# A change to a kernel

A Trainium2 kernel in raw Bass. Each change is traced through the code before it is run; then its result is given, and at the end why.

## The inputs

From the reference program:

~~~python
D_MODEL = 1024
BATCH = 1
SEQ = 512
DEPTH = 2
GRID_W = 64
Q_BLOCK = 128
ROPE_THETA = 10000.0
EPS = 1e-6
GQA_HEADS = 8
GQA_KV_HEADS = 2
GQA_GROUP = GQA_HEADS // GQA_KV_HEADS
GQA_HEAD_DIM = 64
GQA_WIDTH = GQA_HEADS * GQA_HEAD_DIM
GQA_KV_WIDTH = GQA_KV_HEADS * GQA_HEAD_DIM
MLA_HEADS = 8
MLA_Q_RANK = 256
MLA_KV_RANK = 128
MLA_NOPE_DIM = 64
MLA_ROPE_DIM = 32
MLA_V_DIM = 64
MLA_QK_DIM = MLA_NOPE_DIM + MLA_ROPE_DIM
MLA_WIDTH = MLA_HEADS * MLA_V_DIM
MIX_WIDTH = GQA_WIDTH + MLA_WIDTH
IN_SIZES = (GQA_WIDTH, GQA_KV_WIDTH, GQA_KV_WIDTH, MLA_Q_RANK, MLA_KV_RANK + MLA_ROPE_DIM)
IN_WIDTH = sum(IN_SIZES)
IN_OFFSETS = tuple(int(v) for v in np.cumsum(IN_SIZES)[:-1])
MEM_TOKENS = 256
MEM_HEADS = 4
MEM_HEAD_DIM = 128
MEM_WIDTH = MEM_HEADS * MEM_HEAD_DIM
N_EXPERTS = 16
EXPERT_FF = 512
EC_CAPACITY_FACTOR = 2
CHUNK = 64
D_MIX = D_MODEL
A_WIDTH = D_MIX // 4
A_HEADS = 4
A_HEAD_DIM = A_WIDTH // A_HEADS
A_BLOCK = 128
POOL_WINDOWS = (2, 4, 8, 16)
def setup_inputs(seed=0):
    out = dict(first_inputs(seed))
    for name, value in second_inputs(seed + 1).items():
        if name != "x":
            out[name + "_2"] = value
    return out
def setup_inputs(seed=0):
    import zlib
    import numpy as np
    out = dict(_drawn_inputs(seed))
    spreads = {}
    factors = {'ln_mem': 7.04, 'ln_mem_kv': 4.555, 'a_vnorm_g_2': 4.468, 'conv_b_2': 2.714}
    for name, (base, spread) in spreads.items():
        noise = np.random.default_rng([zlib.crc32(name.encode()), seed]).standard_normal(out[name].shape)
        drawn = base * np.exp(spread * noise) if base else spread * noise
        out[name] = __import__('jax').numpy.asarray(drawn.astype(out[name].dtype))
    for name, factor in factors.items():
        out[name] = (out[name] * factor).astype(out[name].dtype)
    return out
~~~

## The kernel

This version passes the check below. Parts that the changes do not touch are left out, as marked.

~~~python
from contextlib import ExitStack
import concourse.bass as bass
from concourse import mybir
F32 = mybir.dt.float32
F32R = mybir.dt.float32r
ALU = mybir.AluOpType
ACT = mybir.ActivationFunctionType
AX = mybir.AxisListType
EPS = 1e-6
KB = 1024
NT = 4
D = 1024
# ... lines 13 to 31 left out
B0 = 16512
OX, OH, OA, OST, OWH, OWL, OT, OC = (k * KB for k in (0, 16, 48, 136, 160, 172, 184, 196))
class Signal:
    def __init__(self, sem, step=1):
        self.sem, self.step, self.n, self.val, self.strict = sem, step, 0, {}, False
    def mark(self, *keys):
        self.n += self.step
        for k in keys:
            self.val[k] = self.n
        return self.sem, self.step
    def point(self, *key):
        self.val[key] = self.n
    def at(self, *key):
        assert not self.strict or key in self.val, key
        return self.sem, self.val.get(key, 0)
    def free(self, b, n):
        return self.sem, self.val.get(("free", b, n), 0)
class Queue:
    def __init__(self, eng):
        self.eng, self.seen = eng, {}
    def wait_ge(self, sem, value):
        if self.seen.get(id(sem), 0) < value:
            self.eng.wait_ge(sem, value)
            self.seen[id(sem)] = value
class Dry:
    def same(self, *a, **k):
        return self
    matmul = transpose = activation = tensor_tensor = tensor_scalar = scalar_tensor_tensor = same
    tensor_copy = tensor_reduce = reciprocal = max = match_replace = tensor_tensor_scan = same
    memset = dma_start = indirect_dma_start = wait_ge = then_inc = same
SEQ = dict(mix=(4, 0, 1, 2, 3, 5, 6, 7), mem=(0, 1, 2, 3))
POS = {kind: {p: i for i, p in enumerate(seq)} for kind, seq in SEQ.items()}
# ... lines 64 to 70 stand in the diff
OSQ_SUM = {3: (0, 3), 6: (4, 6), 7: (7, None)}
def place(i):
    if N1 <= i < N1 + 3:
        return NS + i - N1
    return i if i < N1 else (i - 3) % NS
class Order:
    def __init__(self):
        self.steps, self.later, self.last = [], [], []
        self.banks = [dict(i=i, held=False, since=0, n=0) for i in range(8)]
        self.turn = 0
        self.cur = self.loaded = self.split = 0
        self.limit = NCH
        self.rel = set()
        self.held = None
        self.sbank = {}
        self.rb = []
    def do(self, *step):
        self.steps.append(step)
    def take(self):
        b = min((b for b in self.banks if not b["held"]), key=lambda b: b["since"])
        b["held"] = True
        b["n"] += 1
        return b["i"], b["n"] - 1
    def drop(self, u):
        b = self.banks[u[0]]
        assert b["held"] and b["n"] - 1 == u[1]
        self.turn += 1
        b["held"], b["since"] = False, self.turn
    def tick(self):
        now, self.later = self.later, []
        for f in now:
            f()
# ... lines 103 to 108 left out
    def load(self, after=None):
# ... lines 110 to 168 left out
    def tm(self, src, K, ntile, out, before={}):
# ... lines 170 to 187 left out
    def om(self, src, K, h, out, before={}):
# ... lines 189 to 215 left out
    def scale(self, ns, between=lambda: None):
# ... lines 217 to 228 left out
    def head(self, ns, s, scaled=True):
        two = [(self.chunk(), self.take()) for _ in range(2)]
# ... lines 231 to 242 left out
        self.scale(ns, third)
# ... lines 244 to 247 left out
    def spread(self, l, tile, then):
# ... lines 249 to 255 left out
        def rows():
            rb, past = self.rb.pop(0)
            self.do("rows", l, tile, rb, past)
# ... lines 259 to 264 left out
        self.later.append(rows)
# ... lines 266 to 341 left out
    def mixer(self, l):
# ... lines 343 to 351 left out
            self.do("proj", l, tile, u, i)
            self.drop(u)
        def lat(name, tiles):
            def st1():
                u = self.take()
                self.do("stat", l, name, u)
                self.drop(u)
                def fin(b2):
                    self.do("lat", l, name, b2)
                    self.drop(b2)
                self.spread(l, name, fin)
            self.later.append(st1)
        proj("c0")
        proj("c1")
        i, u = self.chunk(), self.take()
        self.do("kraw", l, i, u)
        self.rel.add(i)
        lat("cq", ("c0", "c1"))
        proj("ckv")
        self.do("kscale", l, u)
        self.drop(u)
        self.later.append(lambda: lat("ck", ("ckv",)))
        def head_tile(tile):
            proj(tile)
            self.tick()
            def st1():
                u = self.take()
                self.do("stat", l, tile, u)
                self.drop(u)
                def st2(b2):
                    self.do("head_norm", l, tile, b2)
                    self.drop(b2)
# ... lines 384 to 389 stand in the diff
                    else:
                        self.later.append(st3)
                self.spread(l, tile, st2)
            self.later.append(st1)
        head_tile("k")
        u = self.take()
        self.do("ksum", l, u)
        self.do("krope", l, u)
        self.drop(u)
        for t in ("q0", "q1", "q2", "q3"):
            head_tile(t)
        i, u = self.fm(s, ns)
        self.do("vT", l, u, i)
        self.drop(u)
        self.do("point", "hdone", l)
        self.do("mk_rope", l, 0)
        self.tick()
        def turn_v():
            u = self.take()
            self.do("turn_v", l, u)
            self.drop(u)
        self.later.append(turn_v)
        i0, i1 = self.chunk(1), self.chunk(1)
        for h in range(8):
            u = self.take()
            self.do("mq", l, h, u, i0, i1)
            self.drop(u)
            if h in (1, 4, 7):
                self.tick()
        self.rel |= {i0, i1}
        i = self.chunk(0)
        for p in range(4):
            u = self.take()
            self.do("mk", l, p, u, i)
            self.drop(u)
        self.tick()
        for p in range(1, 4):
            self.do("mk_rope", l, p)
        for m in range(NT):
            u = self.take()
            self.do("vm", l, m, u, i)
            self.drop(u)
        self.rel.add(i)
        self.do("point", "latent", l)
        def between(n):
            j, r = divmod(n - 1, 8)
# ... lines 436 to 446 stand in the diff
                self.do("whi_half", l, self.split, halves[n])
            if n - 1 in halves:
                self.half_split(l, halves[n - 1])
        halves = {42: 0, 46: 1, 50: 0, 54: 1}
        self.attention("mix", l, 8, 2, 512, between)
        self.do("point", "attended", l)
        self.do("mem_load", l)
        def rows():
            self.tick()
            self.do("mem_rows", l)
        self.om(("y", l), 8, 0, self.residual(3 * l + 1), {(0, 1): self.tick, 1: self.tick, (1, 2): rows, 3: self.flush})
        self.om(("y", l), 8, 1, self.residual(3 * l + 1),
                {c: lambda c=c: self.feat(("memkv", l), 2, 4 * c - 4) for c in (1, 2)})
    def memory(self, l):
        self.do("point", "memory", l)
        self.do("early", l)
        self.limit = self.cur + (17 - NK1 if l else 17)
        ns = 3 * l + 1
        def key(j):
            i, u = self.fm(("memkv", l), None, 256)
            self.do("mem_k", l, j, u, i)
            self.drop(u)
        def nstat():
            u = self.take()
            self.do("nstat", ns, u)
            self.drop(u)
        def nturn():
            u = self.take()
            self.do("nturn", ns, u, 0)
            self.drop(u)
        def keys():
# ... lines 478 to 481 left out
        else:
            key(0)
            key(1)
            self.scale(ns, keys)
# ... lines 486 to 945 left out
def f(ap):
    return ap.bitcast(F32)
class Layout:
    def __init__(self, nc, ps, dram):
        self.ps, self.dram = ps, dram
        n = [0]
        def at(name, off, shape, dt=F32):
            n[0] += 1
            return nc.alloc_sbuf_tensor_at(f"{name}_{n[0]}", shape, dt, offset=B0 + off)
# ... lines 955 to 970 left out
        self.st = at("st", oc, [128, 256])
# ... lines 972 to 996 left out
        self.one = c0[:, C_ONE:C_ONE + 1]
# ... lines 998 to 1003 left out
        self.qs = [A(f"qs{i}", (16 + 2 * i if i < 4 else 2 * i) * KB, [128, 512], F32R) for i in range(8)]
        self.kh = [A(f"kh{i}", (4, 24)[i] * KB, [128, 512], F32R) for i in range(2)]
        self.kl = [A(f"kl{i}", (6, 26)[i] * KB, [128, 512], F32R) for i in range(2)]
# ... lines 1007 to 1014 left out
        self.raw = [at(f"raw{i}", o, [128, 512]) for i, o in enumerate(slot[:3] + [OA, OA + 2 * KB])]
        self.sq = [at(f"sq{i}", o + 2 * KB, [128, 512]) for i, o in enumerate(slot)]
        self.osq = [self.raw[0], self.sq[0], self.raw[1], self.sq[1]]
# ... lines 1018 to 1102 left out
        for l in range(2):
            for s in ("mix", "mem", "moe", "mix2", "ffn"):
                self.acts[s, l] = h8
            self.acts["y2", l] = [(h[:, :], lo[:, :]) for h, lo in zip(self.y2h, self.y2l)]
            self.acts["mo", l] = acts_of(self.moh, self.mol, 4)
            self.acts["memkv", l] = acts_of(self.mTh, self.mTl, 8)
            self.acts["y", l] = acts_of(self.ygh, self.ygl, 4) + acts_of(self.y1h, self.y1l, 4)
            self.acts["inner", l] = acts_of(self.inh, self.inl, 22)
    def pair(self, kind, l, p, h):
        if kind == "mem":
            return [(self.qT[:, p, :], self.kT[:, p, :])], lambda kt: self.mV[:, kt, 128 * p:128 * p + 128]
        if p < 4:
            q, j = self.qs[2 * p + h], p // 2
            return [(q, self.kh[j][:, :]), (q, self.kl[j][:, :])], lambda kt: self.vg[:, kt, 64 * j:64 * j + 64]
        j = 2 * (p - 4) + h
        return [(self.mq[:, j, :], self.mk[:, j, :])], lambda kt: self.vm[:, kt, 64 * j:64 * j + 64]
    def expert(self, l, i):
        wg, wu, wd = self.dram["wg"], self.dram["wu"], self.dram["wd"]
        if i < 16:
            j, r = 0, i
        elif i < 184:
            j, r = divmod(i - 16, 24)
            j += r < 16
        if i >= 160:
            j, r = (6, i - 144) if i < 168 else (7, i - 168)
        if r < 16:
            kc, s, e = r // 4, r // 2 % 2, r % 2
            return (wg, wu)[s][l, 2 * j + e, kc * 256:(kc + 1) * 256, :].rearrange("(p k) n -> p (k n)", p=128)
        k, e = divmod(r - 16, 2)
        return wd[l, 2 * j + e, k * 128:(k + 1) * 128, :]
SLOT = dict(c0=0, c1=1, ckv=2, k=3, q0=4, q1=0, q2=1, q3=2)
STAT = dict(cq=(("c0", "c1"), 16, 1, 1.0 / 256), ck=(("ckv",), 20, 1, 1.0 / 128), k=(("k",), 24, 2, 1.0 / 64))
# ... lines 1135 to 1141 stand in the diff
VEC0 = {"mix": "ln_mix", "memkv": "ln_mem_kv", "mem": "ln_mem", "moe": "ln_ffn"}
SRC = {0: ("mix", 0), 1: ("mem", 0), 2: ("moe", 0), 3: ("mix", 1), 4: ("mem", 1), 5: ("moe", 1), 6: ("mix2", 0),
       7: ("ffn", 0), 8: ("mix2", 1), 9: ("ffn", 1)}
ROWS = {ns: 8 if ns == 6 else 0 for ns in range(10)}
def gain(M, s, l, k):
    if (s, l) == ("mix2", 0):
        return M.lng1[:, k:k + 1]
    if s in VEC0:
        c = l * NV1 + V1[VEC0[s]][0] + k
    else:
        c = 2 * NV1 + l * NV2 + V2[{"mix2": "norm1", "ffn": "norm2"}[s]][0] + k
    return M.vecs[:, c:c + 1]
def vec1(M, l, n, k=0):
    c = l * NV1 + V1[n][0] + k
    return M.vecs[:, c:c + 1]
def vec2(M, l, n, k=0):
    c = 2 * NV1 + l * NV2 + V2[n][0] + k
    return M.vecs[:, c:c + 1]
def all_before(q, S, *point):
    q.wait_ge(*S.pe.at("point", *point))
    q.wait_ge(*S.act.at("point", *point))
    q.wait_ge(*S.dve.at("point", *point))
    q.wait_ge(*S.pool.at("point", *point))
def pe_program(eng, S, M, steps):
    q, pe = Queue(eng), eng
    def claim(u):
        b, n = u
        if n:
            q.wait_ge(*S.act.free(b, n - 1))
            q.wait_ge(*S.dve.free(b, n - 1))
        return M.ps[b]
    def warm(o, n):
# ... lines 1174 to 1184 left out
    for name, *a in steps:
# ... lines 1186 to 1244 left out
        elif name == "nturn":
# ... lines 1246 to 1253 left out
            for m in range(NT):
                t = pe.transpose(o[:, m * 128:(m + 1) * 128], M.st[:, c + m:c + m + 1].to_broadcast([128, 128]), M.ident)
# ... lines 1256 to 1333 left out
        elif name == "stat":
            l, tile, u = a
            tiles, col, n, mul = STAT[tile]
            o = claim(u)
            for m in range(NT):
                for i, x in enumerate(tiles):
                    q.wait_ge(*S.act.at("proj", l, x))
                    t = pe.matmul(o[:, m * n:(m + 1) * n], M.sq[SLOT[x]][:, m * 128:(m + 1) * 128],
                                  M.one if n == 1 else M.b64, start=i == 0, stop=i == len(tiles) - 1)
            t.then_inc(*S.pe.mark(("stat", l, tile)))
        elif name == "turned":
# ... lines 1345 to 1348 left out
            else:
                q.wait_ge(*(S.act if tile in HEADS else S.dve).at("rows", l, tile))
                r = M.tmp[4 + rb] if rb < 2 else M.t2[2]
            for m in range(NT):
                c = COL[tile][0] + m
                x = M.st[:, c:c + 1].to_broadcast([128, 128]) if rb is None else r[:, m * 128:(m + 1) * 128]
# ... lines 1355 to 1398 left out
        elif name == "scores":
# ... lines 1400 to 1405 left out
            if p < 4:
                q.wait_ge(*S.dup[p // 2].at("dup", l))
                q.wait_ge(*S.pool.at("heads", l, f"q{p}", h))
# ... lines 1409 to 1691 left out
def act_program(eng, S, M, steps):
# ... lines 1693 to 1695 left out
    for name, *a in steps:
# ... lines 1697 to 1703 left out
        elif name == "x_sq":
            m, = a
            q.wait_ge(*S.x_in[m].at("x_in"))
            ac.activation(M.xsq[:, m, :], M.xn[:, m, :], ACT.Square, scale=1.0 / 32.0,
# ... lines 1708 to 1713 left out
        elif name == "prep":
# ... lines 1715 to 1717 left out
            if src[0] != "moe":
                q.wait_ge(*S.vec.at("vec"))
                copy(M.acts[src][k][0], M.x[:, k, :], ("hi", src, k), scale=gain(M, *src, k))
# ... lines 1721 to 1745 left out
        elif name == "feat":
# ... lines 1747 to 1751 left out
            for k, u in enumerate(us, k0):
                q.wait_ge(*S.pe.at("feat", s, l, k))
                copy(M.acts[s, l][k][0][:, 0:N], M.ps[u[0]][:, 0:N], ("hi", (s, l), k), scale=gain(M, s, l, k))
                if l == 0:
                    q.wait_ge(*S.pe.at("osum", l, 7))
                    q.wait_ge(*S.dve.at("y", l, 0, 3))
                    copy(M.mT1[:, k, :], M.ps[u[0]][:, 0:N], ("feat_ahead", k), scale=gain(M, s, 1, k))
        elif name == "close":
# ... lines 1760 to 1762 left out
            ac.activation(b[:, :], M.xt[:, m, h * 512:(h + 1) * 512], ACT.Square, scale=1.0 / 32.0,
                          accum_out=M.st[:, 4 * h + m:4 * h + m + 1]).then_inc(
                *S.act.mark(("ss", 10, m, h), ("free",) + u))
        elif name == "final":
            m, = a
            q.wait_ge(*S.pool.at("scale", 10, m))
            q.wait_ge(*S.dve.at("closed", m))
            q.wait_ge(*S.pe.at("point", "closing", m))
            copy(M.xn[:, m, 0:512], M.xt[:, m, 0:512], ("final", m), scale=M.st[:, 8 + m:9 + m])
        elif name == "xt":
            m, half, u = a
            q.wait_ge(*S.pe.at("xt", m, half))
            copy(M.xt[:, m, half * 512:half * 512 + 512], M.ps[u[0]][:, :], ("xt", m, half), ("free",) + u)
        elif name == "proj":
            l, tile, u, i = a
            s = SLOT[tile]
            q.wait_ge(*S.dve.at("rs", i))
            past = {"q1": "cq", "q2": "cq", "q3": "ck"}.get(tile)
            if past:
                q.wait_ge(*S.dve.at("lat", l, past))
                q.wait_ge(*S.pe.at("stat", l, past))
            copy(M.raw[s][:, :], M.ps[u[0]][:, :], ("raw", l, tile))
            copy(M.sq[s][:, :], M.ps[u[0]][:, :], ("proj", l, tile), ("free",) + u, f=ACT.Square)
        elif name == "lat":
            l, t, u = a
            for i, tile in enumerate(STAT[t][0]):
                q.wait_ge(*S.dve.at("lat", l, t, i))
                hi = (M.cqh if t == "cq" else M.ckh)[:, i, :]
                copy(hi, M.tmp[i][:, :], ("hi", (t, l), i))
        elif name == "krope":
            l = a[0]
            q.wait_ge(*S.dve.at("krope", l))
            copy(M.krope[96:128, :], M.krope[64:96, :], ("krope", l))
        elif name == "rows":
            l, tile, rb, past = a
            if tile not in HEADS:
                continue
            col, n = COL[tile]
            q.wait_ge(*S.pool.at("pow", l, tile))
# ... lines 1802 to 1808 stand in the diff
                continue
            q.wait_ge(*S.dve.at("head_rot", l, tile))
            r = slice(64 * g, 64 * g + 64)
            if tile == "k":
                copy(M.kh[g][r, :], M.raw[SLOT[tile]][r, :], ("kh", l, g), scale=64 ** -0.5)
            else:
                copy(M.qs[2 * int(tile[1]) + g][r, :], M.raw[SLOT[tile]][r, :], ("qh", l, tile, g), ("heads", l, tile, g))
        elif name == "vT":
            l, u, i = a
            q.wait_ge(*S.dve.at("rs", i))
            copy(M.PT["mix"][0][:, 0, :], M.ps[u[0]][:, :], ("vT", l), ("free",) + u)
        elif name == "turn_v":
            l, u = a
            q.wait_ge(*S.pe.at("turn_v", l))
            copy(M.vg[:, :, :], M.ps[u[0]][:, :].rearrange("p (m v) -> p m v", m=4), ("vg", l), ("free",) + u)
        elif name == "mq":
            l, h, u, i0, i1 = a
            q.wait_ge(*S.pe.at("mq", l, h))
            copy(M.mq[0:64, h, :], M.ps[u[0]][0:64, :], ("mq", l, h), ("free",) + u, scale=96 ** -0.5)
        elif name == "mk":
            l, p, u, i = a
            q.wait_ge(*S.pe.at("mk", l, p))
            copy(M.mk[0:64, 2 * p, :], M.ps[u[0]][0:64, :], ("mk", l, p), ("free",) + u)
        elif name == "vm":
            l, m, u, i = a
            q.wait_ge(*S.pe.at("vm", l, m))
            for t in ("k", "q0"):
                q.wait_ge(*S.dve.at("head_rot", l, t))
            copy(M.vm[:, m, :], M.ps[u[0]][:, :], ("vm", l, m), ("free",) + u)
        elif name == "scores":
            kind, l, n, u = a
            i, r = divmod(n, NHEAD[kind] * NT)
# ... lines 1841 to 1854 left out
            PT = M.PT[kind]
            if n % 4 in DVE_TURN:
                continue
            q.wait_ge(*S.pe.at("turn_p", kind, l, n))
            if g >= len(PT):
                q.wait_ge(*S.pe.at("values", kind, l, SEQ[kind][(g - len(PT)) // NHEAD[kind]]))
            elif kind == "mix" and g == 2:
                q.wait_ge(*S.pe.at("point", "latent", l))
                q.wait_ge(*S.pool.at("point", "latent", l))
                for m in range(4):
                    q.wait_ge(*S.mk[m].at("mk", l))
            copy(PT[g % len(PT)][:, :, qt * 128:(qt + 1) * 128],
                 M.ps[u[0]][:, 0:NKEY[kind]].rearrange("p (k q) -> p k q", k=KT), ("PT", kind, l, n), ("free",) + u)
        elif name == "mscores":
            l, d, u = a
            c = 64 + 8 * (d % 4)
            q.wait_ge(*S.dve.at("mng", l, d))
            if d > 1:
                q.wait_ge(*S.pe.at("mturn", l, d - 2))
            for i in range(2):
                copy(M.Pr["mem"][d % 2][:, i, :], M.ps[u[0]][:, i * 256:(i + 1) * 256], ("mexp", l, d), ("free",) + u,
                     f=ACT.Exp, bias=M.st[:, c + i:c + 1 + i],
                     accum_out=M.st[:, c + 4 + i:c + 5 + i])
        elif name == "mturn":
            l, d, u = a
            p, qd = divmod(d, 2)
            q.wait_ge(*S.pe.at("mturn", l, d))
            if p > 2:
                q.wait_ge(*S.pe.at("values", "mem", l, p - 3))
            copy(M.PT["mem"][p % 3][:, :, qd * 256:(qd + 1) * 256], M.ps[u[0]][:, :].rearrange("p (k q) -> p k q", k=2),
                 ("PT", "mem", l, d), ("free",) + u)
        elif name == "att_copy":
# ... lines 1887 to 1893 stand in the diff
            kind, l, p, u = a
            if kind == "mem":
                q.wait_ge(*S.pe.at("values", kind, l, p))
                q.wait_ge(*S.pe.at("point", "memory", l))
                copy(M.moh[:, p, :], M.ps[u[0]][:, :], ("hi", ("mo", l), p))
                continue
            if p == 7:
                q.wait_ge(*S.dve.at("oT", l, p))
                q.wait_ge(*S.pool.at("osq_add", l, OSQ_PAST[p]))
                copy(M.osq[OSQ[p]][:, :], M.oT[:, POS["mix"][p], :], ("osq", l, p), f=ACT.Square)
        elif name == "orow":
            l, g, u = a
            if g == 0:
                q.wait_ge(*S.pe.at("turned", l, "o0"))
                q.wait_ge(*S.pool.at("heads", l, "q3"))
                copy(M.raw[2][:, :], M.ps[u[0]][:, :], ("orow", l), ("free",) + u)
        elif name == "y":
            l, g, j, u = a
            q.wait_ge(*S.dve.at("y", l, g, j))
            q.wait_ge(*S.pe.at("point", "latent", l))
            q.wait_ge(*S.pe.at("values", "mix", l, 4 * g + 3))
            copy((M.y1h if g else M.ygh)[:, j, :], M.tmp[j % 2][:, :], ("hi", ("y", l), 4 * g + j))
        elif name == "mem_rows":
            l, = a
            for m in range(2):
                q.wait_ge(*S.mem_in[m].at("mem", l))
                ac.activation(M.mj[:, m, :], M.mx[:, m, :], ACT.Square, scale=1.0 / 32.0,
                              accum_out=M.st[:, 12 + m:13 + m]).then_inc(*S.act.mark(("mj", l, m)))
        elif name == "mem_k":
            l, j, u, i = a
            q.wait_ge(*S.pe.at("fm", i))
            all_before(q, S, "memory", l)
# ... lines 1926 to 1930 left out
        elif name == "mem_q":
            l, j, u, i = a
            q.wait_ge(*S.dve.at("rs", i))
            copy(M.qT[:, j, :], M.ps[u[0]][:, :], ("mem_q", l, j), ("free",) + u, scale=128 ** -0.5)
# ... lines 1935 to 1965 left out
        elif name == "gx":
# ... lines 1967 to 1969 left out
            for k, u in enumerate(us):
                q.wait_ge(*S.pe.at("gx", l, k))
                copy(M.xin[:, k, :], M.ps[u[0]][:, 0:128], ("gx", l, k), ("free",) + u,
                     scale=M.gperm[:, 8 * l + k:8 * l + k + 1])
        elif name == "xT":
# ... lines 1975 to 1979 left out
            for i in range(2 if j == 0 and h == 0 else 0, 4):
                k = 4 * h + i
                copy(M.xin[:, k, :], M.ps[u[0]][:, i * 128:(i + 1) * 128],
                     *((("xin", l, j, h), ("free",) + u) if i == 3 else ()), scale=M.gperm[:, 8 * l + k:8 * l + k + 1])
        elif name == "act":
# ... lines 1985 to 1989 left out
            copy(M.th[:, :], M.ps[G[0]][:, :], ("th", l, j), f=ACT.Tanh, scale=M.st[:, 168 + j:169 + j])
# ... lines 1991 to 1998 left out
        elif name == "yout":
# ... lines 2000 to 2004 left out
            copy(M.Yh[:, h * 512:(h + 1) * 512], M.ps[u[0]][:, :], ("Yh", l, j, h),
                 scale=M.st[:, 160 + j:161 + j])
# ... lines 2007 to 2020 left out
        elif name == "blend":
            l, j, u = a
            q.wait_ge(*S.pe.at("blend", l, j))
            copy(M.xb[j][:, 16:528], M.ps[u[0]][:, :], ("blend", l, j), ("free",) + u, scale=vec2(M, l, "b_scale", j))
        elif name == "V2":
# ... lines 2026 to 2028 left out
            copy(M.V[:, m, :], M.ps[u[0]][:, :], ("V2", l, m), ("free",) + u, scale=M.st[:, c:c + 1])
# ... lines 2030 to 2061 left out
        elif name == "silu_g":
            l, j, u, i = a
            q.wait_ge(*S.dve.at("rs", i))
            copy(M.g[:, j, :], M.ps[u[0]][:, :], ("tanh_g", l, j), f=ACT.Tanh, scale=0.5)
# ... lines 2066 to 2071 left out
        elif name == "conv":
# ... lines 2073 to 2080 left out
            copy(M.t3[s + c][:, :], M.ps[u[0]][:, :], ("conv", l, j, c), f=ACT.Identity, bias=vec2(M, l, "conv_b", t),
                 scale=vec2(M, l, "conv_w", 88 + t))
        elif name == "taps":
            l, j, c, u = a
            if c == 0:
                s = 3 * (j % 2)
                q.wait_ge(*S.dve.at("conv", l, j, 0))
                copy(M.t3[s + 2][:, :], M.t3[s][:, :], ("tanh_f", l, j), f=ACT.Tanh, scale=0.5)
# ... lines 2089 to 2092 left out
def pool_program(eng, S, M, steps):
    q, gp = Queue(eng), eng
    def after_own():
        if S.pool.n:
            q.wait_ge(S.pool.sem, S.pool.n)
    def power(o, n, *keys):
        after_own()
        gp.tensor_tensor(o, o, M.mhalf[:, 0:n], ALU.pow).then_inc(*S.pool.mark(*keys))
    q.wait_ge(*S.c0.at("c0"))
    q.wait_ge(*S.vec.at("vec"))
    for name, *a in steps:
        if name == "point":
            S.pool.point("point", *a)
        elif name == "closed":
# ... lines 2107 to 2110 left out
            gp.tensor_scalar(o, o, EPS, None, ALU.add).then_inc(*S.pool.mark(("closed", m)))
        elif name == "final":
            m, = a
            q.wait_ge(*S.dve.at("ss", 10, m))
            power(M.st[:, 8 + m:9 + m], 1, ("scale", 10, m))
        elif name == "prep":
            ns, k = a
            if ns in (0, 6) or k == 0 or k == 7 and SRC[ns][0] == "moe":
                continue
            q.wait_ge(*S.act.at("nsq", ns, k))
            if k == 1:
                q.wait_ge(*S.act.at("nsq", ns, 0))
            after_own()
            gp.tensor_tensor(M.nacc[:, :], (M.nsq[0] if k == 1 else M.nacc)[:, :], M.nsq[k % 2][:, :], ALU.add).then_inc(
                *S.pool.mark(("nacc", ns, k)))
        elif name == "nstat0":
            q.wait_ge(*S.dve.at("nstat", 0))
            power(M.st[:, 0:4], 4, ("npow", 0))
        elif name == "nstat":
            ns, u = a
            q.wait_ge(*S.dve.at("nstat", ns))
            power(M.st[:, 0:4], 4, ("npow", ns))
        elif name == "nstat6":
            for part, c in ((0, 0), (1, 4)):
                q.wait_ge(*S.dve.at("nstat6", part))
                power(M.st[:, c:c + 4], 4, ("npow6", part))
        elif name == "stat":
            l, tile, u = a
            q.wait_ge(*S.dve.at("stat", l, tile))
            col, n = COL[tile]
            power(M.st[:, col:col + NT * n], NT * n, ("pow", l, tile))
        elif name == "att_out":
            kind, l, p, u = a
            if kind == "mem" or p == 7:
                continue
            q.wait_ge(*S.dve.at("oT", l, p))
            after_own()
            o = M.oT[:, POS["mix"][p], :]
            gp.tensor_tensor(M.osq[OSQ[p]][:, :], o, o, ALU.mult).then_inc(*S.pool.mark(("osq", l, p)))
# ... lines 2150 to 2160 stand in the diff
            after_own()
            x = M.osq[OSQ[OSQ_ADD[p]]][:, :]
            gp.tensor_tensor(x, x, M.osq[OSQ[p]][:, :], ALU.add).then_inc(*S.pool.mark(("osq_add", l, p)))
        elif name == "oscale":
            l, g, u = a
            q.wait_ge(*S.dve.at("oscale", l, g))
            power(M.st[:, 16 + 4 * g:20 + 4 * g], 4, ("pow", l, "o%d" % g))
        elif name == "head_rot":
            l, tile = a
            q.wait_ge(*S.dve.at("head_norm", l, tile))
            q.wait_ge(*S.rope.at("rope", l))
# ... lines 2172 to 2177 stand in the diff
            l, g, j, u = a
            if g == 0:
                q.wait_ge(*S.act.at("hi", ("y", l), j))
                after_own()
                gp.tensor_tensor(M.ygl[:, j, :], M.tmp[j % 2][:, :], f(M.ygh[:, j, :]), ALU.subtract).then_inc(
                    *S.pool.mark(("lo", ("y", l), j)))
        elif name == "mem_rows":
            l, = a
            for m in range(2):
                c = M.st[:, 12 + m:13 + m]
                q.wait_ge(*S.act.at("mj", l, m))
                after_own()
                gp.tensor_scalar(c, c, EPS, None, ALU.add).then_inc(*S.pool.mark())
                power(c, 1, ("mem_scale", l, m))
        elif name == "softmax0":
            l, u = a
            all_before(q, S, "moe", l)
            after_own()
            gp.memset(M.ones[:, :], 1.0).then_inc(*S.pool.mark(("ones", l)))
        elif name == "fetch":
            l, j = a
            q.wait_ge(*S.dve.at("idx", l, j))
            for m in range(NT):
                q.wait_ge(*S.xrow[m].at("xrow", l))
            if j:
                q.wait_ge(*S.pe.at("xT", l, j - 1, 1))
            q.wait_ge(*S.act.at("xg", l, NT - 1))
            gp.indirect_dma_start(M.xr[:, :], None, M.dram["xrow"][l][:, :],
                                  bass.IndirectOffsetOnAxis(M.idx[:, j:j + 1], 0)).then_inc(
                *S.xr.mark(("xr", l, j)))
        elif name == "m2_zero":
            l, = a
            q.wait_ge(*S.pe.at("nturn", 6 + 2 * l, int(l == 0)))
            for t in M.xb + M.ps2:
                after_own()
                gp.memset(t[:, 0:16], 0.0).then_inc(*S.pool.mark(("edges", l)))
# ... lines 2214 to 2216 left out
            gp.memset(M.sg[64:128, :, 0:64], 0.0).then_inc(*S.pool.mark(("sg_zero", l)))
# ... lines 2218 to 2225 left out
def sp_program(eng, S, M, steps):
    q, sp = Queue(eng), eng
    for name, *a in steps:
# ... lines 2229 to 2244 left out
                         allow_slow_non_contiguous=True).then_inc(
                *S.fing.mark(("fing", 0)))
        elif name == "mem_load":
            l, = a
            all_before(q, S, "attended", l)
            for m in range(2):
                sp.dma_start(M.mx[:, m, :], M.dram["mem"][m * 128:(m + 1) * 128, :]).then_inc(
                    *S.mem_in[m].mark(("mem", l)))
            if l == 0:
                for i in range(2):
                    c = i * NV1 + V1["ln_ffn"][0]
                    for half in range(2):
                        for k in range(2):
                            r, col = slice(64 * half, 64 * half + 64), 8 * i + k
                            sp.dma_start(M.gperm[r, col:col + 7:2], M.dram["vecs"][k::2, c + half:c + half + 7:2],
                                         allow_slow_non_contiguous=True).then_inc(*S.gperm.mark(("gperm",)))
        elif name == "mk_rope":
            l, p = a
            q.wait_ge(*S.act.at("krope", l))
            q.wait_ge(*S.dve.at("krope", l))
            q.wait_ge(*S.pe.at("point", "hdone", l))
            sp.dma_start(M.mk[64:128, 2 * p:2 * p + 2, :],
                         M.krope[64:128, :].unsqueeze(1).to_broadcast([64, 2, 512])).then_inc(*S.mk[p].mark(("mk", l)))
        elif name == "head_swap":
            l, tile = a
            i, s = HEADS.index(tile), SLOT[tile]
            q.wait_ge(*S.dve.at("head_norm", l, tile))
            if i > 1:
                q.wait_ge(*S.dve.at("head_rot", l, HEADS[i - 2]))
            for r, o in QUARTERS:
                sp.dma_start(M.sq[s][r, :], M.raw[s][o, :]).then_inc(*S.swap[i % 2].mark(("head", l, tile)))
# ... lines 2276 to 2283 stand in the diff
            l, n = a
            x = (M.k if n % 2 else M.q)[:, n // 2, :]
            q.wait_ge(*S.act.at("qk", l, n))
            if n > 1:
                q.wait_ge(*S.dve.at("rot2", l, n - 2))
            for r, o in QUARTERS:
                sp.dma_start(M.rt[n % 2][r, :], x[o, :]).then_inc(*S.swap[n % 2].mark(("qk", l, n)))
        elif name == "early":
            l, = a
            all_before(q, S, "memory", l)
            for j in range(NK1):
                if l:
                    sp.dma_start(M.kT[:, j, :], M.dram["kmem"][:, 256 * j:256 * j + 256]).then_inc(
                        *S.key_in.mark(("keys",)))
                else:
                    sp.dma_start(M.kw[j][:, :], M.dram["wpk"][AHEAD[j]]).then_inc(*S.key_w[j].mark(("key_w",)))
            for i in (0, 1, 2, 9, 10, 11, 12) if l else (0, 12):
                sp.dma_start(M.slots[l][i][:, :], M.expert(l, i)).then_inc(*S.slot[i].mark(("e", l, i)))
        elif name == "key_ahead":
            j, u = a
            q.wait_ge(*S.act.at("key_ahead", j))
            sp.dma_start(M.dram["kmem"][:, 256 * j:256 * j + 256], M.kw[j][:, 0:256]).then_inc(
                *S.key_out[j].mark(("key_out",)))
        elif name == "eload":
            l, i, after = a
            if after[0] == "keys_ahead":
                q.wait_ge(*S.pe.at("key_ahead", NK1 - 1))
            elif after[0] == "key_out":
                q.wait_ge(*S.key_out[after[1]].at("key_out"))
                if after[1] == NK1 - 1:
                    q.wait_ge(*S.xr.at("xr", l, 0))
# ... lines 2315 to 2363 left out
def dve_program(eng, S, M, steps):
# ... lines 2365 to 2374 left out
    def after_own():
        q.wait_ge(S.dve.sem, S.dve.n)
# ... lines 2377 to 2389 left out
    for name, *a in steps:
# ... lines 2391 to 2400 left out
        elif name == "low":
# ... lines 2402 to 2407 left out
            stt(lo, M.x[:, k, :], gain(M, *src, k), f(hi), ALU.mult, ALU.subtract, ("lo", src, k))
        elif name == "rs":
            ns, i, u, rows = a
            b = M.ps[u[0]][0:rows, :]
            q.wait_ge(*S.pe.at("fm", i))
            q.wait_ge(*S.act.at("R", ns, 0))
            tt(b, b, M.R[ns][0:rows, :], ALU.mult, ("rs", i))
# ... lines 2415 to 2443 left out
        elif name == "wlo":
# ... lines 2445 to 2451 left out
            ve.tensor_tensor(M.wlo[i % NW][:, :], M.stage[i % NSTAGE][:, :], f(M.whi[i % NW][:, :]),
                             ALU.subtract).then_inc(*S.wlo.mark(("w", i)))
        elif name in ("wroute", "wkrope"):
# ... lines 2455 to 2458 left out
            ve.tensor_tensor(M.wrt[i % NW][:, :].rearrange("p (k e) -> p k e", k=8),
                             M.stage[i % NSTAGE][:, :].rearrange("p (k e) -> p k e", k=8)[:, :, 0:32],
                             M.vecs[:, c:c + 8].unsqueeze(2).to_broadcast([128, 8, 32]),
                             ALU.mult).then_inc(*S.wlo.mark(("w", i)))
        elif name == "wlo_half":
# ... lines 2464 to 2466 left out
            ve.tensor_tensor(M.wlo[i % NW][:, c], M.stage[i % NSTAGE][:, c], f(M.whi[i % NW][:, c]),
                             ALU.subtract).then_inc(*S.wlo.mark(("w", i, h), ("w", i)))
        elif name == "feat":
            (s, l), us, ntile, k0 = a
            N = ntile * 128
            for k, u in enumerate(us, k0):
# ... lines 2473 to 2476 left out
                stt(lo[:, 0:N], M.ps[u[0]][:, 0:N], gain(M, s, l, k), f(hi[:, 0:N]), ALU.mult, ALU.subtract,
# ... lines 2478 to 2502 left out
        elif name == "stat":
            l, tile, u = a
            tiles, col, n, mul = STAT[tile]
            q.wait_ge(*S.pe.at("stat", l, tile))
            ts(M.st[:, col:col + NT * n], M.ps[u[0]][:, 0:NT * n], mul, ALU.mult, ("stat", l, tile), ("free",) + u, s2=EPS,
# ... lines 2508 to 2514 left out
        elif name == "rows":
# ... lines 2516 to 2518 left out
            col, n = COL[tile]
# ... lines 2520 to 2523 left out
            ve.tensor_copy(r[:, :].rearrange("p (a f) -> p a f", a=NT * n),
                           M.st[:, col:col + NT * n].unsqueeze(2).to_broadcast([128, NT * n, 128 // n])).then_inc(
                *S.dve.mark(("rows", l, tile)))
        elif name == "lat":
# ... lines 2528 to 2530 left out
            for i, tile in enumerate(tiles):
                q.wait_ge(*S.act.at("raw", l, tile))
# ... lines 2533 to 2538 left out
                stt(M.tmp[i][:, :], M.raw[SLOT[tile]][:, :], vec1(M, l, "mla_q" if t == "cq" else "mla_kv", i),
# ... lines 2540 to 2542 left out
                tt(lo, M.tmp[i][:, :], f(hi), ALU.subtract, ("lo", (t, l), i))
# ... lines 2544 to 2556 left out
        elif name == "head_norm":
            l, tile, u = a
            q.wait_ge(*S.pe.at("turned", l, tile))
            q.wait_ge(*S.act.at("raw", l, tile))
            r = M.raw[SLOT[tile]][:, :]
            stt(r, r, vec1(M, l, "kn" if tile == "k" else "qn"), M.ps[u[0]][:, :], ALU.mult, ALU.mult,
                ("head_norm", l, tile), ("free",) + u)
        elif name == "head_rot":
            l, tile = a
            s = SLOT[tile]
# ... lines 2567 to 2573 left out
            tt(M.raw[s][:, :], M.tmp[3][:, :], M.sq[s][:, :], ALU.add, ("head_rot", l, tile))
        elif name == "head_lo":
            l, tile, g = a
            if tile in POOL_HEADS:
                continue
            r, o = slice(64 * g, 64 * g + 64), slice(64 - 64 * g, 128 - 64 * g)
            if tile == "k":
                q.wait_ge(*S.act.at("kh", l, g))
                stt(M.kl[g][r, :], M.raw[SLOT[tile]][r, :], 64 ** -0.5, f(M.kh[g][r, :]), ALU.mult, ALU.subtract,
                    ("heads", l, tile), ("kl", l, g))
                continue
            y = M.qs[2 * int(tile[1]) + g]
            q.wait_ge(*S.act.at("qh", l, tile, g))
            tt(y[o, :], M.raw[SLOT[tile]][r, :], f(y[r, :]), ALU.subtract, ("heads", l, tile), ("heads", l, tile, g))
# ... lines 2588 to 2632 left out
        elif name == "sums":
# ... lines 2634 to 2640 left out
            ve.tensor_copy(M.tmp[4 + i % 2][:, :].rearrange("p (m h f) -> p m h f", m=NT, h=2),
                           r.rearrange("p (h m) -> p m h", h=2).unsqueeze(3).to_broadcast([128, NT, 2, 64])).then_inc(
                *S.dve.mark(("sums", l, i)))
        elif name == "att_out":
# ... lines 2645 to 2650 left out
            if kind == "mem":
                q.wait_ge(*S.act.at("hi", ("mo", l), p))
                tt(M.mol[:, p, :], M.ps[u[0]][:, :], f(M.moh[:, p, :]), ALU.subtract, ("lo", ("mo", l), p), ("free",) + u)
        elif name == "y":
            l, g, j, u = a
            i = 4 * g + j
            if g == 0:
                q.wait_ge(*S.act.at("orow", l))
                rs = M.raw[2][:, :]
# ... lines 2660 to 2677 left out
            if g == 1:
                q.wait_ge(*S.act.at("hi", ("y", l), i))
                tt(M.y1l[:, j, :], M.tmp[j % 2][:, :], f(M.y1h[:, j, :]), ALU.subtract, ("lo", ("y", l), i))
        elif name == "mem_rows":
# ... lines 2682 to 2685 left out
            if l == 0:
                ve.tensor_tensor_scan(M.identr[:, :], M.one.to_broadcast([128, 128]), M.ident, 0.0, ALU.mult, ALU.add).then_inc(
# ... lines 2688 to 2691 left out
                stt(M.token[:, :], M.iota[:, 0:4], 128.0, M.st[:, 255:256].to_broadcast([128, 4]), ALU.mult, ALU.subtract)
        elif name == "softmax0":
# ... lines 2694 to 2699 left out
            tt(M.lg[:, :, :], v, M.st[:, 16:20].unsqueeze(2).to_broadcast([128, 4, 16]), ALU.subtract, ("free",) + u)
            after_own()
            q.wait_ge(*S.pool.at("npow", 3 * l + 2))
            tt(M.lg[:, :, :], M.lg[:, :, :], M.st[:, 0:4].unsqueeze(2).to_broadcast([128, 4, 16]), ALU.mult, ("lg", l))
            ve.tensor_tensor_scan(M.upto[:, :], M.one.to_broadcast([128, 128]), M.ident, 0.0, ALU.mult, ALU.add).then_inc(
                *S.dve.mark(("upto", l)))
        elif name == "softmax1":
# ... lines 2707 to 2712 left out
            tt(M.aff[:, :, :], M.lg[:, :, :], M.st[:, 24:28].unsqueeze(2).to_broadcast([128, 4, 16]), ALU.mult, ("aff", l))
        elif name == "topk":
# ... lines 2715 to 2727 left out
            rs = M.st[:, 0:4].unsqueeze(2).to_broadcast([128, 4, 8])
# ... lines 2729 to 2733 left out
            ve.tensor_copy(M.affr[:, :, :, 6:8], M.token[:, :].unsqueeze(2).unsqueeze(3).to_broadcast([128, 4, 8, 2])).then_inc(
                *S.dve.mark())
            q.wait_ge(*S.dve.at("mask", l))
            tt(ap[:, :, :, 1], aff, f(ap[:, :, :, 0]), ALU.subtract)
            stt(M.affr[:, :, :, 5], rs, 0.5, f(M.affr[:, :, :, 4]), ALU.mult, ALU.subtract, ("affr", l))
# ... lines 2739 to 2743 left out
        elif name == "select":
# ... lines 2745 to 2748 left out
            for m in range(NT):
                pb = M.posT[:, m, 2 * j:2 * j + 2].unsqueeze(2).to_broadcast([128, 2, 64])
                r = slice(j % 2 * 128, j % 2 * 128 + 128)
                tt(M.Sel[:, m, r].rearrange("p (e s) -> p e s", e=2), pb,
                   M.iota.unsqueeze(1).to_broadcast([128, 2, 64]), ALU.is_equal, ("select", l, j, m))
# ... lines 2754 to 2766 left out
        elif name == "selT":
            l, j = a
            if j == 0:
# ... lines 2770 to 2774 left out
                tt(M.row[:, :, :], M.iota.unsqueeze(1).to_broadcast([128, 8, 64]),
                   M.st[:, 192:200].unsqueeze(2).to_broadcast([128, 8, 64]), ALU.add)
# ... lines 2777 to 2791 left out
        elif name == "yout":
# ... lines 2793 to 2799 left out
            stt(M.Yl[:, o], M.ps[u[0]][:, :], M.st[:, 160 + j:161 + j], f(M.Yh[:, o]), ALU.mult,
                ALU.subtract, ("Yl", l, j, h), ("free",) + u)
# ... lines 2802 to 2810 left out
        elif name == "g_mix":
# ... lines 2812 to 2814 left out
            stt(M.v[:, j, :].rearrange("p (m t) -> p m t", m=4), M.ps[u[0]][:, :].rearrange("p (m t) -> p m t", m=4),
                vec2(M, l, "a_vnorm", j), M.bias[:, j, :].unsqueeze(1).to_broadcast([128, 4, 128]), ALU.mult, ALU.add,
                ("g_mix", l, j), ("free",) + u)
        elif name == "means":
# ... lines 2819 to 2843 left out
            tt(c[:, W], c[:, W], X[:, W], ALU.subtract, ("means", l, j))
# ... lines 2845 to 2866 left out
        elif name == "V2":
# ... lines 2868 to 2873 left out
            stt(V, s.unsqueeze(2).to_broadcast([128, 8, 64]), -1.0 / 64, V, ALU.mult, ALU.add, ("centred", l, m))
# ... lines 2875 to 2889 left out
        elif name == "part":
# ... lines 2891 to 2895 left out
            tt(M.y2l[n][:, :], x, f(M.y2h[n][:, :]), ALU.subtract, ("lo", ("y2", l), n))
# ... lines 2897 to 2921 left out
        elif name == "inlow":
# ... lines 2923 to 2926 left out
            tt(M.inl[:, j, :], cg, f(M.inh[:, j, :]), ALU.subtract, ("lo", ("inner", l), j))
# ... lines 2928 to 2938 left out
        elif name == "final":
            m, = a
            q.wait_ge(*S.pool.at("scale", 10, m))
# ... lines 2942 to 2952 left out
        S = Semaphores(signal)
        ps = [ctx.enter_context(nc.psum_tensor(f"ps{i}", [128, 512], F32)) for i in range(8)]
        M = Layout(nc, ps, dict(x=x_in, mem=mem_in, wpk=wpk, wg=wg, wu=wu, wd=wd, vecs=vecs_in, c0=c0_in, rope1=rope1_in,
                                rope2=rope2_in, dtab=dtab_in, pool=pool_in, sgu=sgu_in, fing=fing_in, out=out,
                                kmem=nc.dram_tensor("kmem", (128, 256 * NK1), F32, kind="Internal").ap(),
                                xrow=[nc.dram_tensor(f"xrow{l}", (512, D), F32, kind="Internal").ap() for l in range(2)]))
# ... lines 2959 to 2980 left out
class Semaphores:
    def __init__(self, signal):
# ... lines 2983 to 2997 left out
        self.dup = [signal(f"key_dup{g}", 16) for g in range(2)]
# ... lines 2999 to 3002 left out
def _consts(np):
# ... lines 3004 to 3017 left out
    def axial(rot):
        ad = rot // 2
        inv = (np.float32(10000.0) ** (-np.arange(0, ad, 2, dtype=np.float32) / np.float32(ad))).astype(np.float32)
        row, col = (t // 64).astype(np.float32), (t % 64).astype(np.float32)
        return np.concatenate([row[:, None] * inv, col[:, None] * inv], axis=1).astype(np.float32)
# ... lines 3023 to 3051 left out
    I = {k: np.asarray(v) for k, v in inputs.items()}
# ... lines 3053 to 3128 left out
~~~

## The check

Each version is built for the chip and then run in the instruction-level simulator with its race detector on. The run must end, and the outputs must be finite and agree with the reference within bounds. A version can fail by a data race, a semaphore race, a deadlock, NaN or inf, wrong values, a read of memory that it has not written, or a refusal by the build. The simulator fills memory that was never written with NaN and refuses most reads of bytes that still belong to an earlier tile.

## Change 1, to the kernel above

~~~diff
--- before.py
+++ after.py
@@ -64,7 +64,7 @@
 ROUTE = (37, FIRST2 - 1)
 KROPE = (3, 41)
 DVE_TURN = (1, 3)
-EARLY = {2: ("k", 0), 3: ("k", 0), 4: ("q0", 0), 5: ("q0", 1), 6: ("k", 1), 7: ("k", 1)}
+EARLY = {0: ("k", 0), 1: ("k", 1), 2: ("q0", 0), 3: ("q0", 1)}
 OSQ = {4: 0, 0: 1, 1: 2, 2: 3, 3: 2, 5: 3, 6: 2, 7: 3}
 OSQ_PAST = {3: 1, 5: 2, 6: 3, 7: 5}
 OSQ_ADD = {1: 0, 2: 0, 3: 0, 5: 4, 6: 4}
@@ -384,6 +384,9 @@
                     self.do("head_swap", l, tile)
                     def st3():
                         self.do("head_rot", l, tile)
+                        if tile == "q2":
+                            for g in range(2):
+                                self.do("head_lo", l, "k", g)
                     if tile == "q3":
                         self.last.append(lambda: self.last.append(lambda: self.last.append(
                             lambda: self.last.append(lambda: self.last.append(st3)))))
@@ -436,11 +439,9 @@
             if n in EARLY:
                 tile, g = EARLY[n]
                 if tile == "k":
-                    self.do(("head_hi", "head_lo")[n % 2], l, tile, g)
+                    self.do("key_dup", l, g)
                 else:
                     self.do("head_lo", l, tile, g)
-                if tile == "k" and n % 2:
-                    self.do("key_dup", l, g)
             elif 0 < j < 4 and r < 4:
                 self.do(("head_hi", "head_lo")[r % 2], l, "q%d" % j, r // 2)
             if n in halves:
@@ -1135,7 +1136,7 @@
 STAT |= {f"q{j}": ((f"q{j}",), 32 + 8 * j, 2, 1.0 / 64) for j in range(4)}
 COL = {n: s[1:3] for n, s in STAT.items()} | {"o0": (16, 1), "o1": (20, 1)} | {f"r{p}": (32, 2) for p in range(4)}
 HEADS = ("k", "q0", "q1", "q2", "q3")
-POOL_HEADS = ("q0", "q1", "q2", "q3")
+POOL_HEADS = ("k", "q0", "q1", "q2", "q3")
 QUARTERS = [(slice(32 * i, 32 * i + 32), slice(32 * (i ^ 1), 32 * (i ^ 1) + 32)) for i in range(4)]
 NHEAD = dict(mix=2, mem=1)
 NKEY = dict(mix=512, mem=256)
@@ -1802,7 +1803,8 @@
             if past:
                 q.wait_ge(*S.pe.at("turned", *past))
             copy(M.tmp[4 + rb][:, :].rearrange("p (a f) -> p a f", a=NT * n),
-                 M.st[:, col:col + NT * n].unsqueeze(2).to_broadcast([128, NT * n, 128 // n]), ("rows", l, tile))
+                 M.st[:, col:col + NT * n].unsqueeze(2).to_broadcast([128, NT * n, 128 // n]), ("rows", l, tile),
+                 scale=64 ** -0.5 if tile == "k" else 1.0)
         elif name == "head_hi":
             l, tile, g = a
             if tile in POOL_HEADS:
@@ -1887,7 +1889,7 @@
             l, p, u = a
             q.wait_ge(*S.pe.at("values", "mix", l, p))
             if p in (4, 0):
-                q.wait_ge(*S.dve.at("heads", l, "k"))
+                q.wait_ge(*S.pool.at("heads", l, "k"))
                 q.wait_ge(*S.pool.at("heads", l, "q0"))
             copy(M.oT[:, POS["mix"][p], :], M.ps[u[0]][:, :], ("oU", l, p), ("free",) + u)
         elif name == "att_out":
@@ -2150,11 +2152,12 @@
         elif name == "head_lo" and a[1] in POOL_HEADS:
             l, tile, g = a
             r, o = slice(64 * g, 64 * g + 64), slice(64 - 64 * g, 128 - 64 * g)
-            x, y = M.raw[SLOT[tile]][r, :], M.qs[2 * int(tile[1]) + g]
+            x, y = M.raw[SLOT[tile]][r, :], M.kh[g] if tile == "k" else M.qs[2 * int(tile[1]) + g]
+            z = M.kl[g][r, :] if tile == "k" else y[o, :]
             q.wait_ge(*S.dve.at("head_rot", l, tile))
             gp.tensor_scalar(y[r, :], x, 1.0, None, ALU.mult).then_inc(*S.pool.mark())
             after_own()
-            gp.tensor_tensor(y[o, :], x, f(y[r, :]), ALU.subtract).then_inc(
+            gp.tensor_tensor(z, x, f(y[r, :]), ALU.subtract).then_inc(
                 *S.pool.mark(("heads", l, tile), ("heads", l, tile, g)))
         elif name == "osq_add":
             l, p = a
@@ -2172,6 +2175,7 @@
             i = HEADS.index(tile)
             if i:
                 q.wait_ge(*S.dve.at("head_rot", l, HEADS[i - 1]))
+            after_own()
             gp.tensor_tensor(M.tmp[3][:, :], M.raw[SLOT[tile]][:, :], M.cosg[:, :], ALU.mult).then_inc(
                 *S.pool.mark(("head_cos", l, tile)))
         elif name == "y":
@@ -2276,8 +2280,7 @@
         elif name == "key_dup":
             l, g = a
             r, o = slice(64 * g, 64 * g + 64), slice(64 - 64 * g, 128 - 64 * g)
-            q.wait_ge(*S.act.at("kh", l, g))
-            q.wait_ge(*S.dve.at("kl", l, g))
+            q.wait_ge(*S.pool.at("heads", l, "k", g))
             for t in (M.kh, M.kl):
                 sp.dma_start(f(t[g][o, :]), f(t[g][r, :])).then_inc(*S.dup[g].mark(("dup", l)))
         elif name == "swap2":
~~~

### Trace

1. The hunks, in order.
 - `EARLY` gets keys 0 to 3: `key_dup` of k at n=0 and n=1, split of q0 at n=2 and n=3.
 - `st3` of tile q2 also issues `head_lo` for k, g=0 and g=1.
 - `between` issues `key_dup` alone for k.
 - `POOL_HEADS` gains "k".
 - ACT `rows` multiplies the k row, in `M.tmp[4 + rb]`, by 64 ** -0.5.
 - ACT `att_copy` for p in (4, 0) waits on `S.pool` instead of `S.dve` for the k heads.
 - Pool `head_lo` writes `M.kh[g]` and `M.kl[g]` for k.
 - Pool `head_rot` gets `after_own()`.
 - SP `key_dup` waits on `("heads", l, "k", g)` of Pool.

2. Does the factor 1/8 survive its move? Before, ACT wrote `kh` with `scale=64 ** -0.5` and DVE formed `kl` as raw*0.125 - kh. Now Pool multiplies by 1.0 and subtracts from unscaled raw. The factor must be in `M.raw[3]`. `rows` puts it into the row tile, and `turned` transposes `r[:, m * 128:(m + 1) * 128]` of that tile for a head, since it waits on `S.act` when `tile in HEADS`. `head_norm` then forms raw = raw * kn * PSUM. The rotation is tmp[3] (raw * cos) plus `M.sq[3]`, which `head_swap` copies from the normalised raw. Both terms carry 0.125 once. The k statistic itself is taken from `M.sq` before this, so the factor does not cancel. Multiplying by a power of two costs no precision. For the other tiles the scale is 1.0. The values close.

3. Could another reader see the scaled row? `krope` and `kscale` work on the MLA part from `kraw`, not on STAT "k". The printed users of the "k" row are `turned` and `head_norm`. Closed on the printed lines.

4. Who still handles k elsewhere? ACT `head_hi` continues for `POOL_HEADS`, and no `head_hi` of k is issued now. DVE `head_lo` continues as well, so its marks `("heads", l, "k")` and `("kl", l, g)` vanish, and so does ACT `("kh", l, g)`. Apart from the wait on `("kh", l, g)` in DVE `head_lo`'s own k branch, which is now skipped, printed waits on them were in `key_dup` and `att_copy`, and both are changed. Pool marks `("heads", l, tile), ("heads", l, tile, g)`, the very names waited for. The unparenthesised expression `M.raw[...][r, :], M.kh[g] if tile == "k" else M.qs[...]` binds the conditional to the second tuple element only, as wanted; for k, `int(tile[1])` is not evaluated.

5. Pool order by hand. For q2: `head_rot` q2 waits `head_norm` q2 and DVE `head_rot` q1, then writes `M.tmp[3]`. Next, k g=0: wait DVE `head_rot` k (earlier in DVE's order than q1), write kh[0] rows 0..63, wait on own count, write kl[0] rows 0..63. Then g=1 on rows 64..127 of kh[1] and kl[1]. Nothing in this chain waits for a later Pool step, and DVE `head_rot` q2 depends on `head_cos` q2, already issued ahead. No cycle. The read-back of kh by the subtract is guarded by `after_own()`, which satisfies the Trainium skill's warning in the GPSIMD reference that consecutive Pool instructions do not synchronise the cores.

6. Is `after_own()` in `head_rot` able to hang? It waits for increments of Pool instructions already issued, guarded by `if S.pool.n`. It only delays. Head q3's `head_cos` now follows the k split completely.

7. Operand legality. Pool accesses SBUF only here; start partitions are 0 and 64; kh and kl are F32R as the `qs` tiles written by the same two instructions are. For k, z stays on rows r. No PSUM is touched.

8. Does the raw k tile survive until its read? `raw[3]` is at OA and slot 3 is used by tile k alone within the head phase (q1, q2, q3 use 0, 1, 2 and q0 uses 4). In attention `oT` position 0 belongs to p=4 and position 1 to p=0; `att_copy` waits on Pool's heads k and q0 for these two. The Pool wait covers the reader which is now Pool. q0's split is later than k's in Pool order, so the pair is covered.

9. `key_dup` in SP. Waiting for the Pool count of `("heads", l, "k", g)` covers the kl write, and that write follows the kh write through `after_own()`. So both source rows exist. Each g issues two DMAs on `S.dup[g]`, +16 each, and the PE waits `S.dup[p // 2].at("dup", l)`, the full 32 for that layer. The destination rows o are disjoint from r. k is never read by PE before `dup`.

10. When are the copies issued relative to scores? `SEQ["mix"]` starts with p=4, occupying n=0..7 with two heads and four tiles; p=0 starts at n=8. Issue positions 0..3 leave more distance than the former 2..7. The q1 to q3 branch starts at n=9, unaffected. At n=0, `divmod(-1, 8)` gives j=-1, r=7, harmless because the EARLY branch is taken. Is `between(0)` called at all? The loop in `attention` is left out. If it started at 1, `key_dup` of g=0 would be missing. This cannot be closed on printed lines.

11. Earlier write of kh and kl: is the memory free? Before, ACT wrote kh after its `vm` copies in program order, thus after PE's latent products; now Pool may write during the head phase, and SP's `key_dup` may also precede them. The offsets within the A region are 4, 6, 24 and 26 KiB. The A base and neighbours such as cqh and ckh are left out. What shows: `qs` fills 8..24 KiB and raw[3], raw[4] lie at OA and OA + 2 KiB, consistent with one packed 28 KiB range if A starts at OA. `vm` waits on `head_rot` of k and q0, so it covers their `sq` slots, not this range by that evidence. The q0 split on Pool has only `head_rot` q0 as a wait and follows `head_cos` q3, so neighbouring qs bytes already had no latent wait. That says nothing certain of kh and kl. The question stays open as a possible data race.

12. Layer 1: could layer 0's reads of kh still be pending? Pool's wait on `head_rot` k of l=1 goes back through PE `turned` and `stat` of l=1, which PE executes after all layer 0 scores, MATMULs completing in program order by the Trainium skill's TensorE page. The dup DMAs of layer 0 were awaited by those scores. Closed.

13. Weighing. Values, names, Pool order and the duplicate chain all close. Two places depend on omitted lines: whether `between(0)` exists, and whether anything used before `latent` lies under kh or kl. The riskiest new access is Pool's early write of `M.kh[g]` and `M.kl[g]`; the printed line ordering it is `q.wait_ge(*S.dve.at("head_rot", l, tile))`, and the read of raw it makes is protected by the new wait in `att_copy`. No printed line leads to a failure, so a pass is forecast, with a data race as the main alternative.

Verdict before the run: it passes the check (chance of passing: 75 in 100).

### Result

The version passed the check.

## Why change 1 passed

A near version failed with a data race:

~~~text
RaceCondition: Serialization hazard (Pool instruction with Q7 core 0 reading SBUF partitions 64-79 then Pool instruction with Q7 core 4 reading SBUF partitions 64-79): the earlier instruction is Pool instruction #21 and engine Pool is only synchronized with Pool instructions through #20 when the current instruction issues; two Q7 cores both reading, or both writing, the same 16 SBUF partitions at the same time can corrupt data and hang the Pool engine (seen on trn2 hardware). Make the Pool engine wait for the earlier instruction's completion before it issues the current one.
Earlier instruction:
[cut]
~~~

From that version to this one:

~~~diff
--- before.py
+++ after.py
@@ -2176,4 +2176,5 @@
             if i:
                 q.wait_ge(*S.dve.at("head_rot", l, HEADS[i - 1]))
+            after_own()
             gp.tensor_tensor(M.tmp[3][:, :], M.raw[SLOT[tile]][:, :], M.cosg[:, :], ALU.mult).then_inc(
                 *S.pool.mark(("head_cos", l, tile)))
~~~

The change puts Pool instructions on a 64-partition half between the full-height `head_rot` multiplies. For k with g=1, `x` is `M.raw[SLOT[tile]][r, :]` with `r` starting at 64. Q7 cores are counted from the operand's start partition, so core 0 handles partitions 64-79. A `head_rot` multiply starts at 0 and gives those partitions to core 4. Pool's own order does not keep the cores apart, as the message and the Trainium skill's GPSIMD reference both say.

The line that keeps it right is the `after_own()` before the write of `M.tmp[3]`. It makes Pool wait for its own latest count, the closing subtract of k, before the map changes.

The near version lacks exactly that line. Its message names core 0 reading 64-79, then core 4 reading 64-79, with Pool synchronised only through #20. The pair is likely the k subtract for g=1 and the `head_rot` multiply of q3, since `st3` of q2 issues the k split just before q3's turn.

Inside the k split both halves use cores 0 to 3, and g=0 from start 0 agrees with the preceding full-height multiply. For g=1 the map does change: that multiply gave partitions 64 to 127 to cores 4 to 7. The `after_own()` inside g=0's `head_lo` has already waited for that multiply, and g=0's own instructions touch only partitions 0 to 63. In the earlier kernel the Pool splits were issued only from attention's `between`; in each layer they presumably came after that layer's `head_rot` multiplies, though the lines that place q3's deferred `st3` are left out.

On a chip. No chip run of this version is shown, and a pass in the simulator leaves that open.

The trace in hindsight. The forecast was right, but the trace missed the main risk. Step 6 says of `after_own()` "It only delays". It also orders the change of core map, and without it the near version races. Step 13 calls "Pool's early write of `M.kh[g]` and `M.kl[g]`" the riskiest new access. The demonstrated risk is the following `head_rot`, where core 4 meets partitions that core 0 had. Step 5 applied the skill's warning only to the read-back of kh.

Steps 10 and 11 rested on left-out lines. The pass settles in the simulator that g=0's `key_dup` is issued and that no unordered access under kh and kl was found. The other numbers recount correctly, such as p=0 starting at n=8.

To carry over. When a change places a Pool instruction starting at partition 64 before one starting at 0, count the Q7 cores from each operand's start.
